# A change to a kernel

A Trainium2 kernel in Tile. Each change is traced through the code before it is run; then its result is given, and at the end why.

## The inputs

From the reference program:

~~~python
D_MODEL = 1024
BATCH = 1
SEQ = 512
DEPTH = 2
CTX_LEN = 256
GRID_W = 64
HEAD_DIM = 64
N_Q_HEADS = 8
N_KV_HEADS = 2
GQA_GROUP = N_Q_HEADS // N_KV_HEADS
Q_WIDTH = N_Q_HEADS * HEAD_DIM
KV_WIDTH = N_KV_HEADS * HEAD_DIM
CONV_WIDTH = D_MODEL - Q_WIDTH
CONV_KERNEL = 31
IN_COLS = Q_WIDTH + 2 * KV_WIDTH + 2 * CONV_WIDTH
Q_BLOCK = 128
ROPE_THETA = 10000.0
ATTN_SCALE = HEAD_DIM ** -0.5
PEER_HEADS = 8
PEER_KEYS = 128
PEER_N = PEER_KEYS * PEER_KEYS
PEER_QDIM = 128
PEER_HALF = PEER_QDIM // 2
PEER_TOPK = 16
PEER_CHUNK = 128
EPS = 1e-6
kernel_name = "hybrid_attn_conformer_peer_dit"
_drawn_inputs = setup_inputs
def setup_inputs(seed: int = 0) -> dict:
    key = jax.random.key(seed)
    ks = jax.random.split(key, 22)
    D = D_MODEL
    def nrm(k, shape, s):
        return jax.random.normal(k, shape, jnp.float32) * s
    return {
        "x": nrm(ks[0], (BATCH, SEQ, D), 1.0),
        "c": nrm(ks[1], (BATCH, D), 1.0),
        "ctx": nrm(ks[2], (BATCH, CTX_LEN, D), 1.0),
        "c_ctx": nrm(ks[3], (D,), 1.0),
        "w_mod": nrm(ks[4], (DEPTH, D, 6 * D), 0.5 * D ** -0.5),
        "b_mod": nrm(ks[5], (DEPTH, 6 * D), 0.02),
        "w_in": nrm(ks[6], (DEPTH, D, IN_COLS), D ** -0.5),
        "q_gain": 1.0 + nrm(ks[7], (DEPTH, HEAD_DIM), 0.02),
        "k_gain": 1.0 + nrm(ks[8], (DEPTH, HEAD_DIM), 0.02),
        "conv_w": nrm(ks[9], (DEPTH, CONV_KERNEL, CONV_WIDTH), CONV_KERNEL ** -0.5),
        "conv_b": nrm(ks[10], (DEPTH, CONV_WIDTH), 0.02),
        "ln_g": 1.0 + nrm(ks[11], (DEPTH, CONV_WIDTH), 0.02),
        "ln_b": nrm(ks[12], (DEPTH, CONV_WIDTH), 0.02),
        "beta_attn": 1.0 + nrm(ks[13], (DEPTH, Q_WIDTH), 0.02),
        "beta_conv": 1.0 + nrm(ks[14], (DEPTH, CONV_WIDTH), 0.02),
        "w_o": nrm(ks[15], (DEPTH, D, D), D ** -0.5),
        "peer_wq": nrm(ks[16], (DEPTH, D, PEER_HEADS * PEER_QDIM), D ** -0.5),
        "peer_keys": nrm(ks[17], (DEPTH, PEER_HEADS, 2, PEER_KEYS, PEER_HALF), PEER_HALF ** -0.5),
        "peer_u": nrm(ks[18], (DEPTH, PEER_N, D), D ** -0.5),
        "peer_v": nrm(ks[19], (DEPTH, PEER_N, D), 0.5),
        "final_g": 1.0 + nrm(ks[20], (D,), 0.02),
    }
def setup_inputs(seed=0):
    import zlib
    import numpy as np
    out = dict(_drawn_inputs(seed))
    spreads = {}
    factors = {'q_gain': 8.0,
     'k_gain': 8.0,
     'conv_b': 3.584,
     'ln_g': 4.63,
     'ln_b': 4.968,
     'beta_attn': 5.155,
     'beta_conv': 5.107,
     'final_g': 2.949}
    for name, (base, spread) in spreads.items():
        noise = np.random.default_rng([zlib.crc32(name.encode()), seed]).standard_normal(out[name].shape)
        drawn = base * np.exp(spread * noise) if base else spread * noise
        out[name] = __import__('jax').numpy.asarray(drawn.astype(out[name].dtype))
    for name, factor in factors.items():
        out[name] = (out[name] * factor).astype(out[name].dtype)
    return out
~~~

## The kernel

This version passes the check below. Parts that the changes do not touch are left out, as marked.

~~~python
from contextlib import ExitStack
import numpy as np
import concourse.bass as bass
import concourse.tile as tile
from concourse import mybir
from concourse.masks import make_identity
from concourse._compat import with_exitstack
F32 = mybir.dt.float32
F32R = mybir.dt.float32r
I32 = mybir.dt.int32
U32 = mybir.dt.uint32
AF = mybir.ActivationFunctionType
ALU = mybir.AluOpType
AX = mybir.AxisListType
P = 128
D = 1024
KD = D // P
SEQ = 512
CTX = 256
T = SEQ + CTX
NL = SEQ // P
NT = T // P
HD = 64
NQ = 8
NKV = 2
QW = 512
CONVK = 31
PAD = CONVK // 2
LSEG = SEQ + 2 * PAD
GW = LSEG + CTX + 2 * PAD
PH = 8
PK = 128
TOPK = 16
SLOTS = PH * TOPK
NEXP = PK * PK
EPS = 1e-6
LN_EPS = 1e-5
NEG = -3.0e38
WC = 256
RUNS = [(0, 1, 16), (1, 1, 8), (2, 1, 5), (3, 1, 4), (4, 1, 3), (5, 3, 2), (8, 8, 1)]
NCAND = sum(r * n for _, r, n in RUNS)
@with_exitstack
def body(ctx: ExitStack, tc: tile.TileContext, io):
    nc = tc.nc
    V, A, G, PE = nc.vector, nc.scalar, nc.gpsimd, nc.tensor
    per = ctx.enter_context(tc.tile_pool(name="per", bufs=1))
    sm = ctx.enter_context(tc.tile_pool(name="sm", bufs=2))
    drp = ctx.enter_context(tc.tile_pool(name="drp", bufs=1, space=bass.MemoryType.DRAM))
    PS = bass.MemoryType.PSUM
    cur = {}
    def small(shape, name):
        pool, tag = cur["small"]
        return pool.tile(shape, F32, tag=tag, name=name)
    def wload(src, name):
        t = cur["w"].tile([P, KD, WC], F32, tag="w", name=name)
        nc.sync.dma_start(t, src.rearrange("(k p) n -> p k n", p=P))
        return t
    ident = per.tile([P, P], F32, name="ident")
    make_identity(nc, ident)
    ones = per.tile([P, P], F32, name="ones")
    V.memset(ones, 1.0)
    cT = per.tile([P, KD, 2], F32, name="cT")
    nc.sync.dma_start(cT, io["cT"])
    xT = per.tile([P, KD, T], F32, name="xT")
    x_src = io["xT"].rearrange("(k p) t -> p k t", p=P)
    for i in list(range(NL, NT)) + list(range(NL)):
        nc.scalar.dma_start(xT[:, :, i * P:(i + 1) * P], x_src[:, :, i * P:(i + 1) * P])
    vecs = per.tile([P, 2, 4, 5], F32, name="vecs")
    nc.scalar.dma_start(vecs, io["vecs"])
    bmod = per.tile([P, 2, 6, KD], F32, name="bmod")
    nc.sync.dma_start(bmod, io["bmod"])
    fg = per.tile([P, KD], F32, name="fg")
    nc.scalar.dma_start(fg, io["fg"])
    iota_i = per.tile([P, PK], I32, name="iota_i")
    G.iota(iota_i, pattern=[[1, PK]], base=0, channel_multiplier=0)
    iota = per.tile([P, PK], F32, name="iota")
    V.tensor_copy(iota, iota_i)
    scT = per.tile([P, KD, 32], F32, name="scT")
    V.memset(scT, 0.0)
    A.activation(scT[:, :, 0:2], cT, AF.Silu)
    sel = per.tile([P, 2], F32, name="sel")
    V.tensor_tensor(out=sel, in0=ident[:, 0:2], in1=ident[:, 32:34], op=ALU.add)
    for g in (2, 3):
        V.tensor_tensor(out=sel, in0=sel, in1=ident[:, 32 * g:32 * g + 2], op=ALU.add)
# ... lines 85 to 88 left out
    def spread(ps, srcs, n):
        last = {}
        for i in range(len(srcs)):
            last[i % 4] = i
        for i, (a, b) in enumerate(srcs):
            q = i % 4
            PE.matmul(ps[32 * q:32 * q + 32, 0:n], a, b, start=i < 4, stop=last[q] == i)
    def mod(l, s):
        m = per.tile([P, KD, 2], F32, name=f"mod{l}_{s}")
        for hf in range(4):
# ... lines 99 to 101 left out
            r = sm.tile([P, 512], F32, tag="c4", name="m4", bufs=1)[:, 0:WC]
# ... lines 103 to 109 left out
    def rsqrt(src, n, scale, eps, name):
        v = sm.tile([P, n], F32, tag=f"rs_v{n}", name="rs_v")
        V.tensor_scalar(v, src, scale, eps, op0=ALU.mult, op1=ALU.add)
        y = sm.tile([P, n], I32, tag=f"rs_y{n}", name="rs_y", bufs=4)
        V.tensor_scalar(y, v.bitcast(I32), 1, None, op0=ALU.logical_shift_right)
        V.tensor_scalar(y, y, -1.0, float(0x5F3759DF), op0=ALU.mult, op1=ALU.add)
        y = y.bitcast(F32)
        t = sm.tile([P, n], F32, tag=f"rs_t{n}", name="rs_t")
        for _ in range(3):
# ... lines 119 to 122 left out
    def col_sums(srcs, n):
        ps = small([P, n * P], "cs4")
        spread(ps, [(ones[:, 0:32], x) for x in srcs], n * P)
        r = sm.tile([P, 512], F32, tag="c4", name="c4", bufs=1)
        A.copy(r[:, 0:n * P], ps)
        ps = small([P, n], "cs")
        for j in range(n):
            PE.matmul(ps[:, j:j + 1], r[:, j * P:(j + 1) * P], sel[:, 0:1], start=True, stop=True)
        return ps
    def rms_rows(tiles, work, tag="sq", width=512, bufs=3):
        n = len(tiles)
        ts = slice(tiles[0] * P, (tiles[0] + n) * P)
        sqs = []
        for k in range(KD):
            sq = work.tile([P, width], F32, tag=tag, name="sq", bufs=bufs)
            A.activation(sq[:, 0:n * P], xT[:, k, ts], AF.Square)
            sqs.append(sq[:, 0:n * P])
        return rows(rsqrt(col_sums(sqs, n), n, 1.0 / D, EPS, "n"), n)
    def rows(cols, n):
        ps = small([P, n * P], "rows")
        for j in range(n):
            dg = sm.tile([P, P], F32, tag="dg", name="dg")
            V.tensor_scalar(dg, ident, cols[:, j:j + 1], None, op0=ALU.mult)
            PE.matmul(ps[:, j * P:(j + 1) * P], ones, dg, start=True, stop=True)
        return ps
    def norm(tiles, hT, work, **kw):
        t0, n = tiles[0] * P, len(tiles) * P
        bc = rms_rows(tiles, work, **kw)
        for k in range(KD):
            V.tensor_tensor(out=hT[k], in0=xT[:, k, t0:t0 + n], in1=bc, op=ALU.mult)
    def modulate(l, which, v, hT):
        for k in range(KD):
            A.activation(hT[k], hT[k], AF.Identity, bias=mods[l, 3 * which][:, k, v:v + 1], scale=mods[l, 3 * which + 1][:, k, v:v + 1])
    LAT, CT = list(range(NL)), list(range(NL, NT))
    def merge(streams, clock, until):
        live = dict(streams)
        for k in live:
            clock.setdefault(k, 0.0)
        wait = set(until)
        while wait:
            k = min(live, key=lambda q: clock[q])
            c = next(live[k][0], None)
            if c is None:
                del live[k]
                wait.discard(k)
            else:
                clock[k] += c * live[k][1]
    def attention_layer(l, st, fgs):
        def pool(name, bufs=1, stack=st, **kw):
            return stack.enter_context(tc.tile_pool(name=f"{name}{l}", bufs=bufs, **kw))
        last = l == 1
        groups = [LAT] if last else [CT, LAT]
        nq = NL if last else NT
        mid = pool("am")
        cur["w"] = pool("aw", 3 if last else 5)
        pbig = pool("pbig", 2, space=PS)
        ppt = pool("ppt", 2, space=PS)
        psm = pool("psm", 1, space=PS)
        ppo = pool("ppo", 1, space=PS)
        hst = st.enter_context(ExitStack())
        hp = pool("ah", 1, hst)
        work = pool("awk", 2, hst)
        hT = hp.tile([P, KD, T], F32, tag="hT", name="hT")
        parts = [(1, CT, [hT[:, k, SEQ:] for k in range(KD)]), (0, LAT, [hT[:, k, 0:SEQ] for k in range(KD)])]
        cur["small"] = (psm, "small")
        for _, g, h in parts:
# ... lines 189 to 199 left out
        rope = mid.tile([P, NL, 2, HD], F32, name="rope")
        convw = mid.tile([P, 4, CONVK], F32, name="convw")
        gains = mid.tile([P, 2, HD], F32, name="gains")
# ... lines 203 to 206 left out
        gq = mid.tile([P, 2, HD], F32, tag="gq", name="gq")
        V.tensor_scalar(gq[:, 0], gains[:, 0], HD ** -0.5, None, op0=ALU.mult)
        V.tensor_copy(gq[:, 1], gains[:, 1])
        rot = mid.tile([P, NL, 2, 2, HD], F32, tag="rot", name="rot")
# ... lines 211 to 215 left out
        qT = mid.tile([P, 4, nq * P], F32, tag="qT", name="qT")
        kT = mid.tile([P, T], F32, tag="kT", name="kT")
        vv = mid.tile([P, NT, NKV * HD], F32, tag="vv", name="vv")
        segs = [(0, SEQ, PAD)] if last else [(0, SEQ, PAD), (SEQ, CTX, LSEG + PAD)]
        gw = LSEG if last else GW
        cw = gw - 2 * PAD
        yT = mid.tile([P, 4, cw], F32, tag="yT", name="yT")
        oaT = qT
        NH = NQ + NKV
        def qkv(i):
            ts = slice(i * P, (i + 1) * P)
            only_kv = last and i >= NL
            ps = pbig.tile([P, 1024], F32, tag="big", name="qkv")
# ... lines 229 to 234 left out
            x = work.tile([P, NH * HD], F32, tag="qk", name="qk")
            A.activation(x[:, c0:], ps[:, c0:NH * HD], AF.Copy)
            A.activation(vv[:, i, :], ps[:, NH * HD:768], AF.Copy)
            sq = work.tile([P, NH * HD], F32, tag="qksq", name="qksq", bufs=1)
            A.activation(sq[:, c0:], ps[:, c0:NH * HD], AF.Square)
            ss = sm.tile([P, NH], F32, tag="ss", name="ss")
# ... lines 241 to 244 left out
            y = work.tile([P, NH, HD], F32, tag="qky", name="qky", bufs=1) if i < NL else None
# ... lines 246 to 256 left out
            if not only_kv:
                pt = ppt.tile([P, 4, P], F32, tag="pt", name="qTp")
# ... lines 259 to 261 left out
            pk = ppt.tile([P, P], F32, tag="pt", name="kTp")
            PE.transpose(pk, x[:, QW:QW + P], ident)
            A.copy(kT[:, ts], pk)
        def glu():
            for b in range(4):
                if b % 2 == 0:
                    wu = [wload(io["w_u"][l][:, 512 * h + b * P:512 * h + b * P + WC], "wu") for h in range(2)]
                gp = work.tile([P, gw], F32, tag="gp", name="gp", bufs=4)
                V.memset(gp, 0.0)
                gps.append(gp)
                for t0, n, g0 in segs:
                    pa = pbig.tile([P, 2, 512], F32, tag="big", name="ua")
# ... lines 274 to 276 left out
                    sg = work.tile([P, SEQ], F32, tag="sg", name="sg")
# ... lines 278 to 280 left out
        gps = []
        def conv():
            for b, gp in enumerate(gps):
                y = yT[:, b, 0:cw]
                V.tensor_scalar(y, gp[:, 0:cw], convw[:, b, 0:1], vecs[:, l, b, 0:1], op0=ALU.mult, op1=ALU.add)
                for k in range(1, CONVK):
                    V.scalar_tensor_tensor(y, gp[:, k:k + cw], convw[:, b, k:k + 1], y, op0=ALU.mult, op1=ALU.add)
                    if k % 3 == 0:
                        yield 1.0
            yield from conv_norm()
        def attend(i):
# ... lines 292 to 294 left out
            po = ppo.tile([P, NQ, HD], F32, tag="po", name="po")
            sums = sm.tile([P, NQ], F32, tag="sums", name="sums")
            def scores(j):
                out = []
                pss = [pbig.tile([P, 1024], F32, tag="big", name="s") for _ in range(NKV)]
# ... lines 300 to 304 left out
                for g in range(NKV):
                    nm = sm.tile([P, 1], F32, tag="nm", name="nm", bufs=4)
                    V.tensor_reduce(out=nm, in_=pss[g][:, 0:nk], axis=AX.X, op=ALU.max, negate=True)
                    p = work.tile([P, T], F32, tag="p", name="p", bufs=4)
# ... lines 309 to 313 left out
            for j in range(4):
# ... lines 315 to 317 left out
                for g in range(NKV):
                    pT = work.tile([P, NT, P], F32, tag="pT", name="pT", bufs=3)
                    for n0 in range(0, len(kt), 3):
                        n1 = min(n0 + 3, len(kt))
                        pt = ppt.tile([P, 3, P], F32, tag="pt", name="pt")
# ... lines 323 to 328 left out
            rs = sm.tile([P, NQ], F32, tag="rsum", name="rsum")
            V.reciprocal(rs, sums)
            o = work.tile([P, QW], F32, tag="o", name="o", bufs=1)
            o3 = o.rearrange("p (h d) -> p h d", d=HD)
            V.tensor_tensor(out=o3, in0=po, in1=rs.unsqueeze(2).to_broadcast([P, NQ, HD]), op=ALU.mult)
            osq = work.tile([P, QW], F32, tag="sg", name="osq")
            V.scalar_tensor_tensor(osq, o, 1.0, o, op0=ALU.mult, op1=ALU.mult, accum_out=oss[:, i:i + 1])
            pt = ppt.tile([P, 4, P], F32, tag="pt", name="oTp")
# ... lines 337 to 340 left out
        oss = sm.tile([P, NT], F32, tag="oss", name="oss")
        def att():
            for g in groups:
                for i in g:
                    yield from attend(i)
                n, t0 = len(g), g[0] * P
                bc = rows(rsqrt(oss[:, g[0]:g[0] + n], n, 1.0 / QW, EPS, "o"), n)
                for f in range(4):
                    V.tensor_tensor(out=oaT[:, f, t0:t0 + n * P], in0=oaT[:, f, t0:t0 + n * P], in1=bc, op=ALU.mult)
                yield 3.0
        def more_mods():
            for m in (((0, 2), (0, 3), (0, 4), (0, 5)) if l == 0 else ((1, 2), (1, 3), (1, 4), (1, 5))):
                yield from mod(*m)
        def conv_norm():
            for t0, n, g0 in segs:
# ... lines 356 to 358 left out
                mu = sm.tile([P, nt], F32, tag="mu", name="mu")
                V.tensor_scalar(mu, col_sums([yT[:, b, ys] for b in range(4)], nt), 1.0 / 512, None, op0=ALU.mult)
                bc = rows(mu, nt)
                sq = [work.tile([P, gw], F32, tag="gp", name="ysq", bufs=4) for _ in range(4)]
# ... lines 363 to 367 left out
                sq = [work.tile([P, gw], F32, tag="gp", name="ysq", bufs=4) for _ in range(4)]
# ... lines 369 to 377 left out
        def project():
            for i in LAT if last else CT + LAT:
                qkv(i)
                yield 11.0
            yield from glu()
        if last:
            merge({"p": (project(), 1.0), "fg": (fgs, 2.9)}, {}, ("p", "fg"))
            v, g, h = parts[0]
            norm(g, h, work, tag="p", width=T, bufs=4)
            modulate(l, 0, v, h)
            for i in CT:
                qkv(i)
        else:
            for _ in project():
                pass
        md = more_mods()
        merge({"att": (att(), 1.0), "conv": (conv(), 2.0 if last else 2.5), "mod": (md, 4.0)}, {}, ("att", "conv"))
        for _ in md:
            pass
        for hf in range(4):
            wo = wload(io["w_o"][l][:, hf * WC:hf * WC + WC], "wo")
            for t0, n, g0 in segs:
                v = 0 if t0 == 0 else 1
                for d in range(2):
                    dd = hf * 2 + d
                    ps = pbig.tile([P, 1024], F32, tag="big", name="wo")
                    for f in range(KD):
                        rhs = oaT[:, f, t0:t0 + n] if f < 4 else yT[:, f - 4, g0 - PAD:g0 - PAD + n]
                        PE.matmul(ps[:, 0:n], wo[:, f, d * P:(d + 1) * P], rhs, start=f == 0, stop=f == KD - 1)
                    V.scalar_tensor_tensor(xT[:, dd, t0:t0 + n], ps[:, 0:n], mods[l, 2][:, dd, v:v + 1], xT[:, dd, t0:t0 + n], op0=ALU.mult, op1=ALU.add)
        if l == 0:
            for m in (0, 1):
                for _ in mod(1, m):
                    pass
    def peer_layer(l, fp):
        dd = LAT if l == 0 else LAT[:3]
        fgt = CT if l == 0 else LAT[3:]
        td = len(dd) * P
        gd = drp.tile([PK // 4, P, 4, td], F32, name=f"gd{l}")
        wd = drp.tile([PK // 4, P, td // 32, 4, 32], F32, name=f"wd{l}")
        with ExitStack() as outer:
            def pool(name, bufs=1, stack=outer, **kw):
                return stack.enter_context(tc.tile_pool(name=f"{name}{l}", bufs=bufs, **kw))
            pdd = pool("pdd", 3, space=PS)
            prt = pool("prt", 5, space=PS)
            st = outer.enter_context(ExitStack())
            hp = pool("hp", 1, st)
            up = pool("up", 2, st)
            rt = pool("rt", 1, st)
            cur["small"] = (prt, "small")
            hhi = hp.tile([P, KD, td], F32R, name="hhi")
            hlo = hp.tile([P, KD, td], F32R, name="hlo")
            keys = rt.tile([P, PH, PK], F32, name="keys")
            nc.sync.dma_start(keys, io["keys"][l])
            tops, hts = {}, {}
            for i in fgt + dd:
                tops[i] = (rt.tile([P, PH, 2, TOPK], F32, name=f"top{i}"), rt.tile([P, PH, 2, TOPK], U32, name=f"tix{i}"))
            def best16(tiles, h, qT, tmp):
                n = len(tiles)
                s = tmp.tile([P, 2, 2, PK], F32, tag="sc", name="sc", bufs=2)
                ps = [prt.tile([P, 2, PK], F32, tag="small", name="sc") for _ in range(2)]
                for c in range(2):
                    cs = slice(c * HD, (c + 1) * HD)
                    for j in range(n):
                        PE.matmul(ps[c][:, j, :], qT[cs, j * P:(j + 1) * P], keys[cs, h, :], start=True, stop=True)
                    A.copy(s[:, c, 0:n], ps[c][:, 0:n])
                for j, i in enumerate(tiles):
                    top, tix = tops[i]
                    for c in range(2):
                        V.max(out=top[:, h, c, 0:8], in_=s[:, c, j, :])
                        V.max_index(out=tix[:, h, c, 0:8], in_max=top[:, h, c, 0:8], in_values=s[:, c, j, :])
                        V.match_replace(out=s[:, c, j, :], in_to_replace=top[:, h, c, 0:8], in_values=s[:, c, j, :], imm_value=NEG)
                        V.max(out=top[:, h, c, 8:16], in_=s[:, c, j, :])
                        V.max_index(out=tix[:, h, c, 8:16], in_max=top[:, h, c, 8:16], in_values=s[:, c, j, :])
            def queries(g, hT, tmp):
                n = len(g) * P
                for h in range(PH):
                    w = tmp.tile([P, KD, P], F32, tag="wq", name="wq", bufs=2)
                    nc.sync.dma_start(w, io["peer_wq"][l][:, h * P:h * P + P].rearrange("(k p) n -> p k n", p=P))
                    ps = prt.tile([P, 512], F32, tag="small", name="pqp")
                    if len(hT) == 1:
                        terms = [(w, hT[0])]
                    else:
                        hi = tmp.tile([P, KD, P], F32R, tag="wqh", name="wqh", bufs=2)
                        lo = tmp.tile([P, KD, P], F32R, tag="wql", name="wql", bufs=2)
                        A.copy(hi, w)
                        G.tensor_tensor(out=lo, in0=w, in1=hi.bitcast(F32), op=ALU.subtract)
                        terms = [(hi, hT[0]), (hi, hT[1]), (lo, hT[0])]
                    for k in range(KD):
                        for m, (a, b) in enumerate(terms):
                            PE.matmul(ps[:, 0:n], a[:, k, :], b[k], start=k == 0 and m == 0, stop=k == KD - 1 and m == len(terms) - 1)
                    q = tmp.tile([P, 512], F32, tag="t2", name="pq", bufs=4)
                    A.copy(q[:, 0:n], ps[:, 0:n])
                    yield 1.0
                    for j in range(0, len(g), 2):
                        best16(g[j:j + 2], h, q[:, j * P:], tmp)
                        yield 2.0 * len(g[j:j + 2])
            def routing(i, rw):
                top, tix = tops[i]
                tif = rw.tile([P, PH, 2, TOPK], F32, tag="tif", name="tif")
                V.tensor_copy(tif, tix)
                V.tensor_scalar(tif[:, :, 0, :], tif[:, :, 0, :], float(PK), None, op0=ALU.mult)
                cand = rw.tile([P, PH, NCAND], F32, tag="cand", name="cand")
                cid = rw.tile([P, PH, NCAND], F32, tag="cid", name="cid")
                for dst, src in ((cand, top), (cid, tif)):
                    at = 0
                    for a, r, n in RUNS:
                        V.tensor_tensor(out=dst[:, :, at:at + r * n].rearrange("p h (r n) -> p h r n", n=n),
                                        in0=src[:, :, 0, a:a + r].unsqueeze(3).to_broadcast([P, PH, r, n]),
                                        in1=src[:, :, 1, 0:n].unsqueeze(2).to_broadcast([P, PH, r, n]), op=ALU.add)
                        at += r * n
                yield 3.0
                best = rw.tile([P, PH, TOPK], F32, tag="best", name="best")
                pos = rw.tile([P, PH, TOPK], U32, tag="pos", name="pos")
                for h in range(PH):
                    V.max(out=best[:, h, 0:8], in_=cand[:, h, :])
                    V.max_index(out=pos[:, h, 0:8], in_max=best[:, h, 0:8], in_values=cand[:, h, :])
                    V.match_replace(out=cand[:, h, :], in_to_replace=best[:, h, 0:8], in_values=cand[:, h, :], imm_value=NEG)
                    V.max(out=best[:, h, 8:16], in_=cand[:, h, :])
                    V.max_index(out=pos[:, h, 8:16], in_max=best[:, h, 8:16], in_values=cand[:, h, :])
                yield 5.0
                posf = rw.tile([P, PH, TOPK], F32, tag="posf", name="posf")
                V.tensor_copy(posf, pos)
                eid = rw.tile([P, PH, TOPK], F32, tag="eid", name="eid", bufs=2)
                for h in range(PH):
                    oh = rw.tile([P, TOPK, NCAND], F32, tag="oh", name="oh")
                    V.tensor_tensor(out=oh, in0=posf[:, h].unsqueeze(2).to_broadcast([P, TOPK, NCAND]),
                                    in1=iota[:, 0:NCAND].unsqueeze(1).to_broadcast([P, TOPK, NCAND]), op=ALU.is_equal)
                    V.tensor_tensor(out=oh, in0=oh, in1=cid[:, h].unsqueeze(1).to_broadcast([P, TOPK, NCAND]), op=ALU.mult)
                    V.tensor_reduce(out=eid[:, h], in_=oh, axis=AX.X, op=ALU.add)
                    yield 2.8
                w = rw.tile([P, PH, TOPK], F32, tag="wk", name="wk", bufs=2)
                V.tensor_tensor(out=w, in0=best, in1=best[:, :, 0:1].to_broadcast([P, PH, TOPK]), op=ALU.subtract)
                A.activation(w, w, AF.Exp)
                ws = rw.tile([P, PH], F32, tag="ws", name="ws")
                V.tensor_reduce(out=ws, in_=w, axis=AX.X, op=ALU.add)
                V.reciprocal(ws, ws)
                V.tensor_tensor(out=w, in0=w, in1=ws.unsqueeze(2).to_broadcast([P, PH, TOPK]), op=ALU.mult)
                routed[i] = (eid.rearrange("p h k -> p (h k)"), w.rearrange("p h k -> p (h k)"))
                yield 1.0
            routed = {}
            mark = []
            fgix = {}
            def fg_routing(rw):
                for i in fgt:
                    yield from routing(i, rw)
                    eid, w = routed[i]
                    off = fp.tile([P, SLOTS], F32, tag="off", name="off", bufs=1)
                    V.tensor_scalar(off, eid, float(l * NEXP), None, op0=ALU.add)
                    uix = fp.tile([P, SLOTS], I32, tag="uix", name="uix")
                    V.tensor_copy(uix, off)
                    wk = fp.tile([P, SLOTS], F32, tag="wk", name="wk")
                    V.tensor_copy(wk, w)
                    fgix[i] = (uix, wk)
                    yield 1.0
            def norm_fg(tmp):
                n = len(fgt) * P
                v = 0 if fgt[0] < NL else 1
                hT = []
                for _ in range((n + P) // (2 * P)):
                    t = fp.tile([P, 2 * D], F32, tag="g", name="hTf", bufs=4)
                    hT += [t[:, k * n:(k + 1) * n] for k in range(2 * D // n)]
                norm(fgt, hT, tmp, tag="t2", bufs=4)
                modulate(l, 1, v, hT)
                return hT
            def fg_tile(i):
# ... lines 544 to 546 left out
                y = fp.tile([P, D], F32, tag="y", name="y", bufs=1)
                dots = fp.tile([P, SLOTS], F32, tag="dots", name="dots", bufs=1)
                act = fp.tile([P, SLOTS], F32, tag="act", name="act", bufs=1)
                def weigh(e, t):
                    if e:
                        V.scalar_tensor_tensor(y, t[:, 1, :], act[:, e:e + 1], y, op0=ALU.mult, op1=ALU.add)
                    else:
                        V.tensor_scalar(y, t[:, 1, :], act[:, 0:1], None, op0=ALU.mult)
                prev = None
                for e in range(SLOTS):
                    t = fp.tile([P, 2, D], F32, tag="g", name="uv", bufs=4)
                    got = G.indirect_dma_start(out=t.rearrange("p c d -> p (c d)"), out_offset=None, in_=io["uv"], in_offset=bass.IndirectOffsetOnAxis(ap=uix[:, e:e + 1], axis=0))
                    tc.add_manual_dep(got.ins, mark[-1].ins.name, mybir.DependencyInfo(mybir.DependencyClass.NoSync, mybir.DependencyReason.DATA), reason="pace")
# ... lines 560 to 576 left out
            def fg_stream():
                for i in fgt:
                    yield from fg_tile(i)
            def w_stream():
                for i in dd:
                    yield from routing(i, r2)
                    eid, w = routed[i]
                    cols = []
                    pe_ = prt.tile([P, 2, P], F32, tag="small", name="eT")
                    PE.transpose(pe_[:, 0], eid, ident)
                    PE.transpose(pe_[:, 1], w, ident)
                    ei = rw.tile([P, P], I32, tag="ei", name="ei")
                    V.tensor_copy(ei, pe_[:, 0])
                    whi = rw.tile([P, P], F32R, tag="whi", name="whi")
                    V.tensor_copy(whi, pe_[:, 1])
                    whi = whi.bitcast(F32)
                    wlo = rw.tile([P, P], F32, tag="wlo", name="wlo")
                    V.tensor_tensor(out=wlo, in0=pe_[:, 1], in1=whi, op=ALU.subtract)
                    for op, k in ((ALU.logical_shift_right, 7), (ALU.bitwise_and, PK - 1)):
                        xi = rw.tile([P, P], I32, tag="xi", name="xi")
                        V.tensor_scalar(xi, ei, k, None, op0=op)
                        xf = rw.tile([P, P], F32, tag="xf", name="xf", bufs=4)
                        V.tensor_copy(xf, xi)
                        cols.append(xf)
                    yield 2.0
                    for blk in range(4):
                        sg = rw.tile([P, PK, 32], F32, tag="sg", name="sg")
                        for t0 in range(0, 32, 4):
                            tt = slice(blk * 32 + t0, blk * 32 + t0 + 4)
                            o1 = rw.tile([P, 4, PK], F32R, tag="o1", name="o1", bufs=2)
                            o2 = rw.tile([P, 4, PK], F32, tag="o2", name="o2", bufs=2)
                            for o, c in ((o1, cols[0]), (o2, cols[1])):
                                V.tensor_tensor(out=o, in0=iota.unsqueeze(1).to_broadcast([P, 4, PK]), in1=c[:, tt].unsqueeze(2).to_broadcast([P, 4, PK]), op=ALU.is_equal)
                            ol = rw.tile([P, 4, PK], F32R, tag="ol", name="ol", bufs=2)
                            G.tensor_tensor(out=ol, in0=o2, in1=wlo[:, tt].unsqueeze(2).to_broadcast([P, 4, PK]), op=ALU.mult)
                            oh = rw.tile([P, 4, PK], F32R, tag="ohw", name="ohw", bufs=2)
                            ps = prt.tile([P, 4, PK], F32, tag="small", name="wps")
                            for j in range(4):
                                t = blk * 32 + t0 + j
                                A.activation(oh[:, j, :], o2[:, j, :], AF.Copy, scale=whi[:, t:t + 1])
                                for n, o in enumerate((oh, ol)):
                                    PE.matmul(ps[:, j, :], o1[:, j, :], o[:, j, :], start=n == 0, stop=n == 1)
                            A.copy(sg[:, :, t0:t0 + 4].rearrange("p i t -> p t i"), ps)
                            yield 1.9
                        nc.sync.dma_start(wd[:, :, (i - dd[0]) * 4 + blk].rearrange("g p c t -> p g c t"), sg.rearrange("p (g c) t -> p g c t", c=4))
            def u_stream():
                for c in range(PK):
                    raw = up.tile([P, KD, P], F32, tag="raw", name="raw", bufs=2)
                    nc.sync.dma_start(raw, io["uT"][l, c])
                    hi = up.tile([P, KD, P], F32R, tag="hi", name="hi")
                    lo = up.tile([P, KD, P], F32R, tag="lo", name="lo")
                    A.copy(hi, raw)
                    mark.append(G.tensor_tensor(out=lo, in0=raw, in1=hi.bitcast(F32), op=ALU.subtract))
                    ps = pdd.tile([P, 512], F32, tag="dd", name="ups")
                    for k in range(KD):
                        for n, (a, b) in enumerate(((hi, hhi), (hi, hlo), (lo, hhi))):
                            PE.matmul(ps[:, 0:td], a[:, k, :], b[:, k, :], start=k == 0 and n == 0, stop=k == KD - 1 and n == 2)
                    ge = up.tile([P, 512], F32, tag="ge", name="ge")
                    A.activation(ge[:, 0:td], ps[:, 0:td], AF.Gelu)
                    nc.sync.dma_start(gd[c // 4, :, c % 4], ge[:, 0:td])
                    yield 24 * td / 2400
            def v_stream(vp):
                vrows = io["uv"].rearrange("(l i g c) (s d) -> l i g c s d", l=2, i=PK, c=4, s=2)
                for g in range(0, PK // 4, 2):
                    his, los = [], []
                    for q in range(2):
                        w = vp.tile([P, td // 32, 4, 32], F32, tag="w", name="w")
                        nc.sync.dma_start(w, wd[g + q])
                        for c2 in range(0, 4, 2):
                            ge = vp.tile([P, 2, td], F32, tag="ge", name="ge", bufs=3)
                            nc.sync.dma_start(ge, gd[g + q, :, c2:c2 + 2])
                            for c in range(2):
                                gc = ge[:, c, :]
                                gb = gc.rearrange("p (b t) -> p b t", t=32)
                                V.tensor_tensor(out=gb, in0=gb, in1=w[:, :, c2 + c, :], op=ALU.mult)
                                hi = vp.tile([P, td], F32R, tag="ahi", name="ahi", bufs=11)
                                A.copy(hi, gc)
                                lo = vp.tile([P, td], F32R, tag="alo", name="alo", bufs=11)
                                V.tensor_tensor(out=lo, in0=gc, in1=hi.bitcast(F32), op=ALU.subtract)
                                his.append(hi)
                                los.append(lo)
                    for dq in range(4):
                        vhl = []
                        for q in range(2):
                            raw = vp.tile([P, 4, 256], F32, tag="vr", name="vr", bufs=3)
                            nc.sync.dma_start(raw, vrows[l, :, g + q, :, 1, dq * 256:dq * 256 + 256])
                            vhi = vp.tile([P, 4, 256], F32R, tag="vhi", name="vhi", bufs=4)
                            vlo = vp.tile([P, 4, 256], F32R, tag="vlo", name="vlo", bufs=4)
                            A.copy(vhi, raw)
                            mark.append(G.tensor_tensor(out=vlo, in0=raw, in1=vhi.bitcast(F32), op=ALU.subtract))
                            vhl.append((vhi, vlo))
                        for d in range(2):
                            ps = pdd.tile([P, 512], F32, tag="dd", name="vps")
                            for c in range(8):
                                vhi, vlo = vhl[c // 4]
                                for n, (a, b) in enumerate(((vhi, his[c]), (vhi, los[c]), (vlo, his[c]))):
                                    PE.matmul(ps[:, 0:td], a[:, c % 4, d * P:(d + 1) * P], b, start=c == 0 and n == 0, stop=c == 7 and n == 2)
                            dd_ = dq * 2 + d
                            xd = xT[:, dd_, 0:td]
                            V.scalar_tensor_tensor(xd, ps[:, 0:td], mods[l, 5][:, dd_, 0:1], xd, op0=ALU.mult, op1=ALU.add)
                        yield 48 * td / 2400
            clock = {}
            n = len(fgt) * P
            r2 = pool("r2", 1, st)
            us = u_stream()
            fgs = fg_stream()
            with tc.tile_pool(name=f"tmp{l}", bufs=1) as tmp:
                bc = rms_rows(dd, tmp, tag="t2", bufs=4)
                for k in range(KD):
                    h = tmp.tile([P, 512], F32, tag="t2", name="xn", bufs=4)[:, 0:td]
                    V.tensor_tensor(out=h, in0=xT[:, k, 0:td], in1=bc, op=ALU.mult)
                    A.activation(h, h, AF.Identity, bias=mods[l, 3][:, k, 0:1], scale=mods[l, 4][:, k, 0:1])
                    A.copy(hhi[:, k, :], h)
                    V.tensor_tensor(out=hlo[:, k, :], in0=h, in1=hhi[:, k, :].bitcast(F32), op=ALU.subtract)
                def prep_fg():
                    hT = norm_fg(tmp)
                    yield 1.0
                    for j, i in enumerate(fgt):
                        ht = fp.tile([P, D], F32, tag="ht", name="ht")
                        for hf in range(2):
                            ph = prt.tile([P, 512], F32, tag="small", name="htp")
                            for k in range(4):
                                PE.transpose(ph[:, k * P:(k + 1) * P], hT[hf * 4 + k][:, j * P:(j + 1) * P], ident)
                            A.copy(ht[:, hf * 512:hf * 512 + 512], ph)
                        hts[i] = ht
                    yield from queries(fgt, (hT,), tmp)
                    yield from fg_routing(r2)
                merge({"r": (prep_fg(), 1.0), "u": (us, 2.0)}, clock, ("r",))
                clock["fg"] = clock["r"]
                merge({"r": (queries(dd, ([hhi[:, k, :] for k in range(KD)], [hlo[:, k, :] for k in range(KD)]), tmp), 1.3), "u": (us, 2.0), "fg": (fgs, 6.3 if l == 0 else 8.5)}, clock, ("r",))
            rw = pool("rw", 1, st)
            clock["w"] = clock["r"]
            merge({"fg": (fgs, 6.3 if l == 0 else 8.5), "w": (w_stream(), 1.5), "u": (us, 1.2)}, clock, ("w", "u"))
            st.close()
            t0 = max(clock.values())
            clock["v"] = t0
            clock["fg"] = max(clock["fg"], t0)
            with tc.tile_pool(name=f"vp{l}", bufs=2) as vp:
                merge({"fg": (fgs, 6.3 if l == 0 else 8.5), "v": (v_stream(vp), 1.0)}, clock, ("v",) if l == 0 else ("v", "fg"))
        return fgs
    fgs = None
    for l in range(2):
        with ExitStack() as st:
            attention_layer(l, st, fgs)
        if l == 0:
            fp = ctx.enter_context(tc.tile_pool(name="fp", bufs=2))
        fgs = peer_layer(l, fp)
    with tc.tile_pool(name="fin", bufs=2) as work, tc.tile_pool(name="pfin", bufs=2, space=PS) as pfin:
        cur["small"] = (pfin, "small")
        bc = rms_rows(LAT, work)
        for k in range(KD):
            o = work.tile([P, SEQ], F32, tag="of", name="of")
            V.scalar_tensor_tensor(o, xT[:, k, 0:SEQ], fg[:, k:k + 1], bc, op0=ALU.mult, op1=ALU.mult)
            nc.sync.dma_start(io["out"][k * P:(k + 1) * P, :], o)
def _rope():
    n = HD // 4
    inv = (np.float32(10000.0) ** (-np.arange(n, dtype=np.float32) / np.float32(n))).astype(np.float32)
    t = np.arange(SEQ)
    row, col = (t // 64).astype(np.float32), (t % 64).astype(np.float32)
    ang = np.concatenate([row[:, None] * inv, col[:, None] * inv], -1).astype(np.float32)
    c, s = np.cos(ang), np.sin(ang)
    return np.ascontiguousarray(np.stack([np.concatenate([c, c], -1), np.concatenate([-s, s], -1)], 1), dtype=np.float32)
def _arrays(x, c, ctx, c_ctx, w_mod, b_mod, w_in, q_gain, k_gain, conv_w, conv_b, ln_g, ln_b,
            beta_attn, beta_conv, w_o, peer_wq, peer_keys, peer_u, peer_v, final_g):
    perm = np.arange(QW).reshape(NKV, NQ // NKV, HD).transpose(1, 0, 2).reshape(-1)
    qkv = np.concatenate([np.arange(QW)[perm], np.arange(QW, QW + 2 * NKV * HD)])
    def fm(a):
        return a.reshape(2, -1, P).transpose(2, 0, 1)
# ... lines 745 to 762 left out
def kernel(**inputs):
    import concourse.bacc as bacc
    from concourse.bass_utils import run_bass_kernel_spmd
    arrays = {f"in_{k}": np.ascontiguousarray(a) for k, a in _arrays(**{k: np.asarray(a) for k, a in inputs.items()}).items()}
    nc = bacc.Bacc("TRN2", target_bir_lowering=False, num_devices=1)
    io = {k[3:]: nc.dram_tensor(k, a.shape, mybir.dt.from_np(a.dtype), kind="ExternalInput").ap() for k, a in arrays.items()}
    io["out"] = nc.dram_tensor("out", (D, SEQ), F32, kind="ExternalOutput").ap()
    with tile.TileContext(nc, schedule_with_timeline_sim=True) as tc:
        body(tc, io)
    r = run_bass_kernel_spmd(nc, [arrays], core_ids=[0])
    return np.ascontiguousarray(np.asarray(r.results[0]["out"]).T).reshape(1, SEQ, D)
~~~

## The check

Each version is built for the chip and then run in the instruction-level simulator with its race detector on. The run must end, and the outputs must be finite and agree with the reference within bounds. A version can fail by a data race, a semaphore race, a deadlock, NaN or inf, wrong values, a read of memory that it has not written, or a refusal by the build. The simulator fills memory that was never written with NaN and refuses most reads of bytes that still belong to an earlier tile. Tile gives a tile its slot at its first write; tiles of one tag take their slots in the order in which the code first writes them, while other ready work may be reordered; a deadlock over slots is found when the kernel is built.

## Change 1, to the kernel above

~~~diff
--- before.py
+++ after.py
@@ -71,7 +71,7 @@
     nc.sync.dma_start(bmod, io["bmod"])
     fg = per.tile([P, KD], F32, name="fg")
     nc.scalar.dma_start(fg, io["fg"])
-    iota_i = per.tile([P, PK], I32, name="iota_i")
+    iota_i = sm.tile([P, PK], I32, tag="dg", name="iota_i")
     G.iota(iota_i, pattern=[[1, PK]], base=0, channel_multiplier=0)
     iota = per.tile([P, PK], F32, name="iota")
     V.tensor_copy(iota, iota_i)
@@ -169,7 +169,7 @@
                 clock[k] += c * live[k][1]
     def attention_layer(l, st, fgs):
         def pool(name, bufs=1, stack=st, **kw):
-            return stack.enter_context(tc.tile_pool(name=f"{name}{l}", bufs=bufs, **kw))
+            return stack.enter_context(tc.tile_pool(name=f"{name}{l}", bufs=bufs, reuse_waits="tile", **kw))
         last = l == 1
         groups = [LAT] if last else [CT, LAT]
         nq = NL if last else NT
@@ -391,19 +391,35 @@
             for _ in project():
                 pass
         md = more_mods()
-        merge({"att": (att(), 1.0), "conv": (conv(), 2.0 if last else 2.5), "mod": (md, 4.0)}, {}, ("att", "conv"))
+        merge({"att": (att(), 1.0), "conv": (conv(), 1.6), "mod": (md, 2.4)}, {}, ("att", "conv"))
         for _ in md:
             pass
+        hst.close()
+        op = pool("ao", 1)
+        split = {}
+        for t0, n, g0 in segs:
+            for f in range(KD):
+                src = oaT[:, f, t0:t0 + n] if f < 4 else yT[:, f - 4, g0 - PAD:g0 - PAD + n]
+                hi = op.tile([P, n], F32R, name="ohi")
+                lo = op.tile([P, n], F32R, name="olo")
+                A.copy(hi, src)
+                V.tensor_tensor(out=lo, in0=src, in1=hi.bitcast(F32), op=ALU.subtract)
+                split[t0, f] = (hi, lo)
         for hf in range(4):
             wo = wload(io["w_o"][l][:, hf * WC:hf * WC + WC], "wo")
+            whi = op.tile([P, KD, WC], F32R, tag="whi", name="whi")
+            wlo = op.tile([P, KD, WC], F32R, tag="wlo", name="wlo")
+            A.copy(whi, wo)
+            G.tensor_tensor(out=wlo, in0=wo, in1=whi.bitcast(F32), op=ALU.subtract)
             for t0, n, g0 in segs:
                 v = 0 if t0 == 0 else 1
                 for d in range(2):
                     dd = hf * 2 + d
                     ps = pbig.tile([P, 1024], F32, tag="big", name="wo")
                     for f in range(KD):
-                        rhs = oaT[:, f, t0:t0 + n] if f < 4 else yT[:, f - 4, g0 - PAD:g0 - PAD + n]
-                        PE.matmul(ps[:, 0:n], wo[:, f, d * P:(d + 1) * P], rhs, start=f == 0, stop=f == KD - 1)
+                        hi, lo = split[t0, f]
+                        for m, (a, b) in enumerate(((whi, hi), (whi, lo), (wlo, hi))):
+                            PE.matmul(ps[:, 0:n], a[:, f, d * P:(d + 1) * P], b, start=f == 0 and m == 0, stop=f == KD - 1 and m == 2)
                     V.scalar_tensor_tensor(xT[:, dd, t0:t0 + n], ps[:, 0:n], mods[l, 2][:, dd, v:v + 1], xT[:, dd, t0:t0 + n], op0=ALU.mult, op1=ALU.add)
         if l == 0:
             for m in (0, 1):
@@ -417,7 +433,7 @@
         wd = drp.tile([PK // 4, P, td // 32, 4, 32], F32, name=f"wd{l}")
         with ExitStack() as outer:
             def pool(name, bufs=1, stack=outer, **kw):
-                return stack.enter_context(tc.tile_pool(name=f"{name}{l}", bufs=bufs, **kw))
+                return stack.enter_context(tc.tile_pool(name=f"{name}{l}", bufs=bufs, reuse_waits="tile", **kw))
             pdd = pool("pdd", 3, space=PS)
             prt = pool("prt", 5, space=PS)
             st = outer.enter_context(ExitStack())
@@ -427,12 +443,10 @@
             cur["small"] = (prt, "small")
             hhi = hp.tile([P, KD, td], F32R, name="hhi")
             hlo = hp.tile([P, KD, td], F32R, name="hlo")
-            keys = rt.tile([P, PH, PK], F32, name="keys")
-            nc.sync.dma_start(keys, io["keys"][l])
             tops, hts = {}, {}
-            for i in fgt + dd:
+            for i in dd:
                 tops[i] = (rt.tile([P, PH, 2, TOPK], F32, name=f"top{i}"), rt.tile([P, PH, 2, TOPK], U32, name=f"tix{i}"))
-            def best16(tiles, h, qT, tmp):
+            def best16(tiles, h, qT, keys, tmp):
                 n = len(tiles)
                 s = tmp.tile([P, 2, 2, PK], F32, tag="sc", name="sc", bufs=2)
                 ps = [prt.tile([P, 2, PK], F32, tag="small", name="sc") for _ in range(2)]
@@ -449,7 +463,7 @@
                         V.match_replace(out=s[:, c, j, :], in_to_replace=top[:, h, c, 0:8], in_values=s[:, c, j, :], imm_value=NEG)
                         V.max(out=top[:, h, c, 8:16], in_=s[:, c, j, :])
                         V.max_index(out=tix[:, h, c, 8:16], in_max=top[:, h, c, 8:16], in_values=s[:, c, j, :])
-            def queries(g, hT, tmp):
+            def queries(g, hT, keys, tmp):
                 n = len(g) * P
                 for h in range(PH):
                     w = tmp.tile([P, KD, P], F32, tag="wq", name="wq", bufs=2)
@@ -470,7 +484,7 @@
                     A.copy(q[:, 0:n], ps[:, 0:n])
                     yield 1.0
                     for j in range(0, len(g), 2):
-                        best16(g[j:j + 2], h, q[:, j * P:], tmp)
+                        best16(g[j:j + 2], h, q[:, j * P:], keys, tmp)
                         yield 2.0 * len(g[j:j + 2])
             def routing(i, rw):
                 top, tix = tops[i]
@@ -498,15 +512,15 @@
                 yield 5.0
                 posf = rw.tile([P, PH, TOPK], F32, tag="posf", name="posf")
                 V.tensor_copy(posf, pos)
-                eid = rw.tile([P, PH, TOPK], F32, tag="eid", name="eid", bufs=2)
+                eid = rw.tile([P, PH, TOPK], F32, tag="eid", name="eid")
                 for h in range(PH):
                     oh = rw.tile([P, TOPK, NCAND], F32, tag="oh", name="oh")
                     V.tensor_tensor(out=oh, in0=posf[:, h].unsqueeze(2).to_broadcast([P, TOPK, NCAND]),
                                     in1=iota[:, 0:NCAND].unsqueeze(1).to_broadcast([P, TOPK, NCAND]), op=ALU.is_equal)
-                    V.tensor_tensor(out=oh, in0=oh, in1=cid[:, h].unsqueeze(1).to_broadcast([P, TOPK, NCAND]), op=ALU.mult)
+                    G.tensor_tensor(out=oh, in0=oh, in1=cid[:, h].unsqueeze(1).to_broadcast([P, TOPK, NCAND]), op=ALU.mult)
                     V.tensor_reduce(out=eid[:, h], in_=oh, axis=AX.X, op=ALU.add)
                     yield 2.8
-                w = rw.tile([P, PH, TOPK], F32, tag="wk", name="wk", bufs=2)
+                w = rw.tile([P, PH, TOPK], F32, tag="wk", name="wk")
                 V.tensor_tensor(out=w, in0=best, in1=best[:, :, 0:1].to_broadcast([P, PH, TOPK]), op=ALU.subtract)
                 A.activation(w, w, AF.Exp)
                 ws = rw.tile([P, PH], F32, tag="ws", name="ws")
@@ -587,35 +601,28 @@
                     PE.transpose(pe_[:, 1], w, ident)
                     ei = rw.tile([P, P], I32, tag="ei", name="ei")
                     V.tensor_copy(ei, pe_[:, 0])
-                    whi = rw.tile([P, P], F32R, tag="whi", name="whi")
-                    V.tensor_copy(whi, pe_[:, 1])
-                    whi = whi.bitcast(F32)
-                    wlo = rw.tile([P, P], F32, tag="wlo", name="wlo")
-                    V.tensor_tensor(out=wlo, in0=pe_[:, 1], in1=whi, op=ALU.subtract)
+                    wT = rw.tile([P, P], F32, tag="wT", name="wT")
+                    V.tensor_copy(wT, pe_[:, 1])
                     for op, k in ((ALU.logical_shift_right, 7), (ALU.bitwise_and, PK - 1)):
                         xi = rw.tile([P, P], I32, tag="xi", name="xi")
                         V.tensor_scalar(xi, ei, k, None, op0=op)
-                        xf = rw.tile([P, P], F32, tag="xf", name="xf", bufs=4)
+                        xf = rw.tile([P, P], F32, tag="xf", name="xf", bufs=2)
                         V.tensor_copy(xf, xi)
                         cols.append(xf)
                     yield 2.0
                     for blk in range(4):
-                        sg = rw.tile([P, PK, 32], F32, tag="sg", name="sg")
+                        sg = rw.tile([P, PK, 32], F32, tag="sg", name="sg", bufs=2)
                         for t0 in range(0, 32, 4):
                             tt = slice(blk * 32 + t0, blk * 32 + t0 + 4)
-                            o1 = rw.tile([P, 4, PK], F32R, tag="o1", name="o1", bufs=2)
-                            o2 = rw.tile([P, 4, PK], F32, tag="o2", name="o2", bufs=2)
+                            o1 = rw.tile([P, 4, PK], F32, tag="o1", name="o1", bufs=3)
+                            o2 = rw.tile([P, 4, PK], F32, tag="o2", name="o2", bufs=3)
                             for o, c in ((o1, cols[0]), (o2, cols[1])):
                                 V.tensor_tensor(out=o, in0=iota.unsqueeze(1).to_broadcast([P, 4, PK]), in1=c[:, tt].unsqueeze(2).to_broadcast([P, 4, PK]), op=ALU.is_equal)
-                            ol = rw.tile([P, 4, PK], F32R, tag="ol", name="ol", bufs=2)
-                            G.tensor_tensor(out=ol, in0=o2, in1=wlo[:, tt].unsqueeze(2).to_broadcast([P, 4, PK]), op=ALU.mult)
-                            oh = rw.tile([P, 4, PK], F32R, tag="ohw", name="ohw", bufs=2)
                             ps = prt.tile([P, 4, PK], F32, tag="small", name="wps")
                             for j in range(4):
                                 t = blk * 32 + t0 + j
-                                A.activation(oh[:, j, :], o2[:, j, :], AF.Copy, scale=whi[:, t:t + 1])
-                                for n, o in enumerate((oh, ol)):
-                                    PE.matmul(ps[:, j, :], o1[:, j, :], o[:, j, :], start=n == 0, stop=n == 1)
+                                A.activation(o2[:, j, :], o2[:, j, :], AF.Copy, scale=wT[:, t:t + 1])
+                                PE.matmul(ps[:, j, :], o1[:, j, :], o2[:, j, :], start=True, stop=True)
                             A.copy(sg[:, :, t0:t0 + 4].rearrange("p i t -> p t i"), ps)
                             yield 1.9
                         nc.sync.dma_start(wd[:, :, (i - dd[0]) * 4 + blk].rearrange("g p c t -> p g c t"), sg.rearrange("p (g c) t -> p g c t", c=4))
@@ -680,7 +687,11 @@
             r2 = pool("r2", 1, st)
             us = u_stream()
             fgs = fg_stream()
-            with tc.tile_pool(name=f"tmp{l}", bufs=1) as tmp:
+            with tc.tile_pool(name=f"tmp{l}", bufs=1, reuse_waits="tile") as tmp:
+                keys = tmp.tile([P, PH, PK], F32, name="keys")
+                nc.sync.dma_start(keys, io["keys"][l])
+                for i in fgt:
+                    tops[i] = (tmp.tile([P, PH, 2, TOPK], F32, name=f"top{i}"), tmp.tile([P, PH, 2, TOPK], U32, name=f"tix{i}"))
                 bc = rms_rows(dd, tmp, tag="t2", bufs=4)
                 for k in range(KD):
                     h = tmp.tile([P, 512], F32, tag="t2", name="xn", bufs=4)[:, 0:td]
@@ -699,29 +710,29 @@
                                 PE.transpose(ph[:, k * P:(k + 1) * P], hT[hf * 4 + k][:, j * P:(j + 1) * P], ident)
                             A.copy(ht[:, hf * 512:hf * 512 + 512], ph)
                         hts[i] = ht
-                    yield from queries(fgt, (hT,), tmp)
+                    yield from queries(fgt, (hT,), keys, tmp)
                     yield from fg_routing(r2)
                 merge({"r": (prep_fg(), 1.0), "u": (us, 2.0)}, clock, ("r",))
                 clock["fg"] = clock["r"]
-                merge({"r": (queries(dd, ([hhi[:, k, :] for k in range(KD)], [hlo[:, k, :] for k in range(KD)]), tmp), 1.3), "u": (us, 2.0), "fg": (fgs, 6.3 if l == 0 else 8.5)}, clock, ("r",))
+                merge({"r": (queries(dd, ([hhi[:, k, :] for k in range(KD)], [hlo[:, k, :] for k in range(KD)]), keys, tmp), 1.3), "u": (us, 2.0), "fg": (fgs, 6.2 if l == 0 else 8.5)}, clock, ("r",))
             rw = pool("rw", 1, st)
             clock["w"] = clock["r"]
-            merge({"fg": (fgs, 6.3 if l == 0 else 8.5), "w": (w_stream(), 1.5), "u": (us, 1.2)}, clock, ("w", "u"))
+            merge({"fg": (fgs, 6.2 if l == 0 else 8.5), "w": (w_stream(), 1.5), "u": (us, 1.2)}, clock, ("w", "u"))
             st.close()
             t0 = max(clock.values())
             clock["v"] = t0
             clock["fg"] = max(clock["fg"], t0)
-            with tc.tile_pool(name=f"vp{l}", bufs=2) as vp:
-                merge({"fg": (fgs, 6.3 if l == 0 else 8.5), "v": (v_stream(vp), 1.0)}, clock, ("v",) if l == 0 else ("v", "fg"))
+            with tc.tile_pool(name=f"vp{l}", bufs=2, reuse_waits="tile") as vp:
+                merge({"fg": (fgs, 6.2 if l == 0 else 8.5), "v": (v_stream(vp), 1.0)}, clock, ("v",) if l == 0 else ("v", "fg"))
         return fgs
     fgs = None
     for l in range(2):
         with ExitStack() as st:
             attention_layer(l, st, fgs)
         if l == 0:
-            fp = ctx.enter_context(tc.tile_pool(name="fp", bufs=2))
+            fp = ctx.enter_context(tc.tile_pool(name="fp", bufs=2, reuse_waits="tile"))
         fgs = peer_layer(l, fp)
-    with tc.tile_pool(name="fin", bufs=2) as work, tc.tile_pool(name="pfin", bufs=2, space=PS) as pfin:
+    with tc.tile_pool(name="fin", bufs=2, reuse_waits="tile") as work, tc.tile_pool(name="pfin", bufs=2, reuse_waits="tile", space=PS) as pfin:
         cur["small"] = (pfin, "small")
         bc = rms_rows(LAT, work)
         for k in range(KD):
~~~

### Trace

1. The diff, hunk by hunk.
- `iota_i` moves from `per` to `sm`, tag "dg" (2 slots, shared with `dg` in `rows`), [128,128] int32.
- `reuse_waits="tile"` is added to the attention pools.
- Attention tail: new merge weights, `hst.close()`, a new pool "ao" with `bufs=1`, tiles named "ohi" and "olo" kept in `split`, tiles "whi" and "wlo", and three F32R matmuls per `f` into the `pbig` tag "big".
- `reuse_waits="tile"` is added to the peer pools.
- `keys` and the `fgt` entries of `tops` leave `rt`; `best16` and `queries` take `keys` as an argument.
- `eid` and "wk" in `r2` drop from 2 slots to 1; the `oh` multiply moves to GpSimd.
- `w_stream`: `whi`/`wlo` become one `wT`; `xf` goes 4 to 2 slots, `sg` 1 to 2, `o1`/`o2` 2 to 3 and F32; one matmul per `j`.
- `keys` and the `fgt` tops are allocated in `tmp`; merge weight 6.3 becomes 6.2; `reuse_waits` is added to `tmp`, `vp`, `fp`, `fin`, `pfin`.

2. Does `iota_i` hold a "dg" slot too long? It is written by `G.iota(iota_i, ...)` and read once, by `V.tensor_copy(iota, iota_i)`. Each partition holds 512 B, the same as a `dg` tile. Every later reader uses `iota`. The slot is free again after that copy, and the first `dg` has the second slot in any case.

3. `reuse_waits="tile"` is added to the pools. Nothing below rests on it.

4. Is `hst.close()` early? It closes "ah" (`hT`) and "awk" (`work`). After it the printed code reads `oaT`, `yT` (both in `mid`), `wload` tiles (`cur["w"]`, pool "aw"), `pbig`, `mods` and `xT`, none of them in `hst`. `att` and `conv` are both in the `until` set and have ended; `md` is drained by `for _ in md: pass` before the close. `mod`, `attend`, `conv_norm`, `glu` and `qkv` are partly left out. The printed lines use no closed pool.

5. How many slots do the split tiles have? `op = pool("ao", 1)` gives `bufs=1`. The lines are `hi = op.tile([P, n], F32R, name="ohi")` and `lo = op.tile([P, n], F32R, name="olo")`. There is no `tag`, no `bufs`, and the name is the same on every trip, unlike `name=f"top{i}"` in `peer_layer`, which keeps its tiles apart by `i`. The default tag is therefore common to all trips of the loop: one slot for every `hi` and one slot for every `lo`.

6. The split loop for l = 0, with `segs = [(0, 512, 15), (512, 256, 557)]`.
- Trip (0, 0): `A.copy(hi, oaT[:, 0, 0:512])` takes the single "ohi" slot, 2 KiB per partition; the subtract takes the "olo" slot.
- Trip (0, 1): a second `hi` needs the same slot, so its copy waits for the release of `hi` (0, 0).
- Trip (0, 7): source `yT[:, 3, 0:512]`, eighth in line.
- Trip (512, 7): source `yT[:, 3, 542:798]`, inside `cw = 828 - 30 = 798`, sixteenth in line.
All 16 pairs are stored by `split[t0, f] = (hi, lo)` and read by the matmuls only in the next loop.

7. When is `hi` (0, 0) released? A tile is released after all its accessors. `hi, lo = split[t0, f]` is read for every `hf` in 0..3 and `d` in 0..1: eight output blocks, two matmuls each on `hi` (m = 0 and m = 2). The last is at hf = 3, d = 1, f = 0, m = 2. The question is whether all sixteen could run before any f = 1 matmul, which would let the slot turn over.

8. Each (hf, segment, d) block takes `ps = pbig.tile([P, 1024], F32, tag="big", name="wo")`, and `pbig = pool("pbig", 2, space=PS)` has two slots. The "big" tiles are first written in code order: (hf 0, t0 0, d 0), (hf 0, t0 0, d 1), (hf 0, t0 512, d 0), and so on. The first two can be open together. The third needs the release of one of the first two, which follows its `V.scalar_tensor_tensor(xT[:, dd, ...], ps[:, 0:n], ...)`, which follows the matmuls f = 0..7 into that tile. The f = 1 matmuls read `hi` (0, 1). The chain is:
- the copy into `hi` (0, 1) waits for the release of `hi` (0, 0);
- that release waits for the matmul at hf = 3, d = 1, f = 0;
- that matmul needs a "big" slot, which comes only after one of the first two "big" tiles, (hf 0, t0 0, d 0) and (hf 0, t0 0, d 1), is released;
- either tile waits for its f = 1 matmul, which reads `hi` (0, 1).
The cycle is closed, and no reordering opens it.

9. A second path gives the same cycle. `whi` has tag "whi" in the `bufs=1` pool, so `whi` of hf = 1 waits until all readers of `whi` of hf = 0 are done, the f = 1 matmuls among them, while `hi` (0, 0) has readers at hf = 1. The "olo" slot behaves alike through m = 1. Layer 1, with one segment and eight pairs, repeats it.

10. Could space refuse the build first? With shared slots "ao" holds 2 + 2 KiB for the pairs and 8 + 8 KiB for `whi` and `wlo`, 20 KiB per partition. `hst.close()` frees `hT` alone at 8 × 768 × 4 B = 24 KiB, plus `work`. The attention phase does not grow. The operands are legal in place: GpSimd's subtract touches only SBUF, and each matmul writes `ps[:, 0:n]` with n ≤ 512, one bank, `start` on f = 0, m = 0 only.

11. The peer changes, briefly.
- `keys` in `tmp`: loaded by `nc.sync.dma_start(keys, io["keys"][l])` before both `queries` calls, and both end inside the `with` since "r" is in `until`.
- `fgt` tops in `tmp`: distinct names, written in `best16`, read by `fg_routing` inside `prep_fg`, before `tmp` closes.
- `eid`, "wk" with one slot: the readers (`off`, `wk` copy, or the two transposes) come before the next `routing` call writes again, and none depends on that call.
- `oh` on GpSimd: `oh` and `cid` are SBUF tiles; Tile orders the Vector write, the GpSimd multiply and the Vector reduce.
- `xf` with two slots: two live tiles per `i`, `cols[0]` and `cols[1]`, whose readers all precede the next tile's writes.
- `o2[:, j, :]` is scaled in place by `wT[:, t]` after `is_equal` wrote it; the product equals the former high plus low sum, and `start=True, stop=True` accumulates nothing.
- SBUF in `rw`: `sg` adds 16 KiB, `o1`/`o2` add 4 KiB, `ol`/`ohw` free 8 KiB, `keys` leaves `rt`. The total cannot be formed because `fg_tile` and `mod` are partly left out.

12. Weighing. The slot cycle of steps 8 and 9 is certain on every schedule and arises in layer 0's output projection, ahead of any peer code. A space refusal in the peer phase is only possible. The forecast is a deadlock over the "ohi" and "olo" slots, found when the kernel is built.

Verdict before the run: it deadlocks (chance of passing: 4 in 100).

### Result

The version deadlocked.

~~~text
DeadlockException: Deadlock detected!
Tile whi_2945 (needed by I-2947, InstTensorCopy from kernel.py::412) is waiting for a slot of tag 'whi' (without tag= or offset=, a tile's tag is its name) of pool 'ao0' (bufs=1); all of that tag's slots are held by whi_2835.
Tile wq_3807 (needed by I-3808, InstDMACopy from kernel.py::470) is waiting for a slot of tag 'wq' (without tag= or offset=, a tile's tag is its name) of pool 'tmp0' (bufs=2); all of that tag's slots are held by wq_3689, wq_3731.
Tile ohi_2773 (needed by I-2775, InstTensorCopy from kernel.py::405) is waiting for a slot of tag 'ohi' (without tag= or offset=, a tile's tag is its name) of pool 'ao0' (bufs=1); all of that tag's slots are held by ohi_2769.
If the tiles on a line above must be live at the same time, raise bufs= for their tag or give some of them another tag.
  line 781, in kernel: with tile.TileContext(nc, schedule_with_timeline_sim=True) as tc:
~~~

## Trying a fix

Steps 5 to 8 found it: ohi_2773 waits for the one 'ohi' slot of 'ao0', held by ohi_2769. The whi_2945 line is step 9's path; wq_3807 waits further downstream, on queries behind the stalled projection. Each stored hi and lo needs its own tag.

~~~diff
--- before.py
+++ after.py
@@ -401,6 +401,6 @@
             for f in range(KD):
                 src = oaT[:, f, t0:t0 + n] if f < 4 else yT[:, f - 4, g0 - PAD:g0 - PAD + n]
-                hi = op.tile([P, n], F32R, name="ohi")
-                lo = op.tile([P, n], F32R, name="olo")
+                hi = op.tile([P, n], F32R, name=f"ohi{t0}_{f}")
+                lo = op.tile([P, n], F32R, name=f"olo{t0}_{f}")
                 A.copy(hi, src)
                 V.tensor_tensor(out=lo, in0=src, in1=hi.bitcast(F32), op=ALU.subtract)
~~~

All sixteen pairs can now be live, so the first blocks finish and `whi` turns over. In layer 0 "ao" grows to 48 + 16 = 64 KiB per partition, against about 74 KiB freed by `hst.close()` in printed tiles; layer 1 needs 48 against about 69. The remaining risk is a fault the deadlock hid. Chance of passing: 88 in 100.

The patched version passed the check.

The build and the simulated check both pass, so the two names cure the fault; the patched version was not run on a chip. "Each stored hi and lo needs its own tag" is too strong: its own slot is needed, and one tag with enough `bufs` gives that too. The patch costs SBUF space and keeps every matmul of the change. The rest of change 1 ran only together, so no hunk is proven alone.

## Why change 1 failed

The rule comes from the message: "without tag= or offset=, a tile's tag is its name". Tiles kept for a later loop need as many slots as are live together. Before the change the matmuls read `oaT` and `yT` directly from `mid`, so the output projection made no tile in a loop that had to outlive its trip. The single-slot `whi` was no fault of its own: it only orders one `hf` after another.

On a chip. The build stops while the instructions are being ordered, so no program exists and nothing reaches a chip.

The trace in hindsight. Steps 5 to 9 decided it. Step 9's path through `whi` is the one the message prints; step 8's path through "big" holds by the code but is not printed, and "olo" is not named. Step 10's 20 KiB counts shared slots; the patched version needs 64 KiB in layer 0, and the build found room. Step 11 left the `rw` total open, and the build settled it too. For this check the patched version also clears the early `hst.close()`, `reuse_waits="tile"` and the reduced `eid`, "wk" and `xf` slots, run together.

To carry over. When a change keeps tiles made in a loop beyond their trip, as `split` does, count the tiles live together against the slots of their tag; without `tag=` or `offset=`, a fixed name is one tag for all trips.
